# A change to a kernel

A Trainium2 kernel in Tile. Each change is traced through the code before it is run; then its result is given, and at the end why.

## The inputs

From the reference program:

~~~python
D_MODEL = 2048
BATCH = 1
SEQ = 256
DEPTH = 1
D_MIX = D_MODEL
D_MLSTM = D_MIX // 2
D_HGRN = D_MIX - D_MLSTM
M_HEADS = 4
M_DV = D_MLSTM // M_HEADS
M_DQK = M_DV // 2
H_HEADS = 8
H_DH = D_HGRN // H_HEADS
CONV_W = 4
CHUNK = 64
D_FF = int(math.ceil(8 * D_MODEL / 3 / 256)) * 256
N_MOD = 6
EPS = 1e-5
DEEPNORM_ALPHA = (2 * DEPTH) ** 0.25
DEEPNORM_BETA = (8 * DEPTH) ** -0.25
IN_COLS = (2 * M_HEADS * M_DQK,
           D_MLSTM,
           D_MLSTM,
           M_HEADS,
           M_HEADS,
           D_HGRN,
           D_HGRN,
           D_HGRN,
           D_HGRN)
D_IN = sum(IN_COLS)
SPLIT_IDX = tuple(int(s) for s in np.cumsum(IN_COLS)[:-1])
kernel_name = "hymba_mlstm_hgrn2_deepnorm_adaln"
_first_inputs = setup_inputs
_narrow_inputs = setup_inputs
~~~

The reference program's inputs, by name, type and shape:

~~~text
x: float32 [1, 256, 2048]
c: float32 [1, 2048]
w_mod: float32 [1, 2048, 12288]
b_mod: float32 [1, 12288]
w_in: float32 [1, 2048, 7176]
conv_w: float32 [1, 4, 1024]
conv_b: float32 [1, 1024]
b_igate: float32 [1, 4]
b_fgate: float32 [1, 4]
mlstm_norm_w: float32 [1, 1024]
hgrn_norm_w: float32 [1, 1024]
lb_logits: float32 [1, 1024]
w_out: float32 [1, 2048, 2048]
ln1_g: float32 [1, 2048]
ln1_b: float32 [1, 2048]
w_gate: float32 [1, 2048, 5632]
w_up: float32 [1, 2048, 5632]
w_down: float32 [1, 5632, 2048]
ln2_g: float32 [1, 2048]
ln2_b: float32 [1, 2048]
~~~

## The kernel

This version passes the check below. Parts that the changes do not touch are left out, as marked.

~~~python
import concourse.bass as bass
from concourse import mybir
F32 = mybir.dt.float32
F32R = mybir.dt.float32r
U8 = mybir.dt.uint8
AF = mybir.ActivationFunctionType
ALU = mybir.AluOpType
P = 128
T = 256
D = 2048
KT = D // P
DFF = 5632
FB = DFF // P
ALPHA = 2.0 ** 0.25
EPS = 1e-5
LEVELS = (2, 4, 8, 16, 32)
SECT = {"fq": 3080, "qk": 0, "i": 5128, "g": 6152, "v": 1024, "o": 2048}
GROUP_TILES = [("fq", 0), ("fq", 1), ("fq", 2), ("fq", 3), ("qk", 0), ("qk", 1), ("g", 0), ("g", 1), ("i", 0), ("i", 1), ("v", 0), ("v", 1)]
LATE = ("o",)
NG = 4
KG = KT // NG
PK = {}
_at = 0
for _n, _w in (("bmod", 96), ("cw", 32), ("cb", 8), ("mn", 8), ("hn", 8), ("lb", 8), ("l1g", 16), ("l1b", 16), ("l2g", 16), ("l2b", 16), ("big", 1), ("bfg", 1), ("c", 16)):
    PK[_n] = (_at, _at + _w)
    _at += _w
NPK = _at
NCST = 576
NMK = 384
PE_SECT = ()
DVE_SECT = ()
RATE = (0.3, 1.5, 1)
CFG = dict(big=12, med=9, wr=5, mr=3, wh=3, wl=3, s5=3, t=4)
def win_plan():
    plan = []
    for k in range(KG):
        for c in range(2):
            plan.append((k, 1, SECT["fq"] + 1024 * c, 1024))
    def four(k0, s, c0):
        if s in "iv":
            plan.extend([(k0, 2, c0, 512), (k0 + 2, 2, c0, 512)])
        else:
            plan.extend([(k0, 4, c0, 256), (k0, 4, c0 + 256, 256)])
    for g in range(NG):
        for s, i in GROUP_TILES[4 if g == 0 else 0 :]:
            four(g * KG, s, SECT[s] + 512 * i)
    for s in LATE:
        for i in range(2):
            for g in range(NG):
                four(g * KG, s, SECT[s] + 512 * i)
    return plan
def build(nc, tc, d):
    from contextlib import ExitStack
    with ExitStack() as ctx:
        cst = ctx.enter_context(tc.tile_pool(name="cst", bufs=1))
        wr = ctx.enter_context(tc.tile_pool(name="wr", bufs=CFG["wr"]))
        wh = ctx.enter_context(tc.tile_pool(name="wh", bufs=CFG["wh"]))
        wl = ctx.enter_context(tc.tile_pool(name="wl", bufs=CFG["wl"]))
        mr = ctx.enter_context(tc.tile_pool(name="mr", bufs=CFG["mr"]))
        big = ctx.enter_context(tc.tile_pool(name="big", bufs=CFG["big"]))
        med = ctx.enter_context(tc.tile_pool(name="med", bufs=CFG["med"]))
        sm = ctx.enter_context(tc.tile_pool(name="sm", bufs=2))
        psp = ctx.enter_context(tc.tile_pool(name="psp", bufs=8, space=bass.MemoryType.PSUM))
        cnt = [0]
        def A(dt=F32, n=2048, name="a"):
            cnt[0] += 1
            return big.tile([P, n], dt, tag="a", name=f"{name}{cnt[0]}")
        def M(n=1024, name="m"):
            cnt[0] += 1
            return med.tile([P, n], F32, tag="m", name=f"{name}{cnt[0]}")
        def ps():
            cnt[0] += 1
            return psp.tile([P, 512], F32, tag="ps", name=f"ps{cnt[0]}")
        def S(n, tag, p=P, bufs=None, dt=F32):
            cnt[0] += 1
            kw = {} if bufs is None else {"bufs": bufs}
            return sm.tile([p, n], dt, tag=tag, name=f"{tag}{cnt[0]}", **kw)
        sets = {AF.Exp: "natural_log_exp_and_others", AF.Ln: "natural_log_exp_and_others", AF.Silu: "silu_and_others", AF.Sigmoid: "sigmoid_and_others"}
        table = {"set": None, "load": None, "used": []}
        order = mybir.DependencyInfo(mybir.DependencyClass.NoSync, mybir.DependencyReason.DATA)
        def use_set(f):
            if table["set"] == sets[f]:
                return
            load = nc.scalar.preload_act_table_set(sets[f]).ins
            for i in table["used"]:
                tc.add_manual_dep(load, i.name, order, reason="table")
            table.update(set=sets[f], load=load, used=[])
        def act(out, in_, f, **kw):
            if f in sets:
                use_set(f)
            i = nc.scalar.activation(out, in_, f, **kw).ins
            if f in sets:
                tc.add_manual_dep(i, table["load"].name, order, reason="table")
                table["used"].append(i)
        tt = nc.vector.tensor_tensor
        ts = nc.vector.tensor_scalar
        stt = nc.vector.scalar_tensor_tensor
        mm = nc.tensor.matmul
        cb = A(name="cb")
        crow = M(name="crow")
        nc.sync.dma_start(crow[0:1], d["c"][:, 0:1024])
        nc.sync.dma_start(crow[64:65], d["c"][:, 1024:2048])
        pk = cst.tile([P, NPK], F32, name="pk")
        nc.sync.dma_start(pk, d["pk"])
        kc = cst.tile([P, NCST], F32, name="kc")
        mk = cst.tile([P, NMK], U8, name="mk")
        def pc(n, i=0, w=1):
            return pk[:, PK[n][0] + i : PK[n][0] + i + w]
        ident = kc[:, 0:128]
        eps = cst.tile([P, 1], F32, name="eps")
        nc.gpsimd.memset(eps, EPS)
        ones = {}
        for n in (128, 256, 768, 2048):
            ones[n] = cst.tile([P, P], F32, name=f"ones{n}")
            nc.gpsimd.memset(ones[n], 1.0 / n)
        one = cst.tile([P, P], F32, name="one1")
        nc.gpsimd.memset(one, 1.0)
        for i in range(4):
            o = ps()
            p0 = 64 * (i // 2)
            mm(o, one[p0 : p0 + 1, :], crow[p0 : p0 + 1, 512 * (i % 2) : 512 * (i % 2) + 512], start=True, stop=True)
            act(cb[:, 512 * i : 512 * i + 512], o, AF.Silu)
        init = cst.tile([P, 96], F32, name="init")
        nc.vector.tensor_copy(init, pc("bmod", 0, 96))
        for s in (1, 2, 4, 5):
            ts(init[:, 16 * s : 16 * s + 16], pc("bmod", 16 * s, 16), 1.0, None, ALU.add)
        ca = cst.tile([P, 16], F32, name="ca")
        act(ca, pc("c", 0, 16), AF.Silu)
        modc = cst.tile([P, 96], F32, name="modc")
        def mod(j):
            a = S(1, "ma", bufs=4)
            for w in range(2):
                t = mr.tile([P, 1024], F32, tag="m", name=f"m{j}_{w}")
                nc.sync.dma_start(t, d["wmod"][2 * j + w])
                i0, o = (init[:, j : j + 1], a) if w == 0 else (a, modc[:, j : j + 1])
                nc.vector.tensor_tensor_reduce(t, t, cb[:, 1024 * w : 1024 * w + 1024], 1.0, i0, ALU.mult, ALU.add, o)
                yield
        def run(gen):
            for _ in gen:
                pass
        def mod_pe(i, s):
            acc = psp.tile([P, 512], F32, tag="ps", name=f"mp{s}")
            for k in range(KT):
                for w in range(2):
                    t = mr.tile([P, 1024], F32, tag="m", name=f"mk{s}_{k}_{w}")
                    nc.sync.dma_start(t, d["wmk"][2 * (KT * i + k) + w])
                    for j in range(4):
                        q = slice(32 * j, 32 * j + 32)
                        mm(acc[q, T * w : T * w + T], ca[:, k : k + 1].broadcast_to([P, 32]), t[:, T * j : T * j + T], start=k == 0 and w == 0, stop=k == KT - 1, tile_position=(0, 32 * j), skip_group_check=True)
                    if k < KT - 1 or w == 0:
                        yield
            row = S(512, "s5", bufs=CFG["s5"])
            act(row, acc, AF.Copy)
            o = ps()
            for j in range(4):
                nc.tensor.transpose(o[:, P * j : P * j + P], row[:, P * j : P * j + P], ident)
            for w in range(2):
                for e in range(2):
                    c = slice(16 * s + 8 * w + e, 16 * s + 8 * w + 8, 2)
                    a = P * (2 * w + e)
                    tt(modc[:, c], o[:, a : a + P : 32], init[:, c], ALU.add)
            yield
        def col(s, k):
            return modc[:, 16 * s + k : 16 * s + k + 1]
        def wtile(src, n=2048, cut=1024):
            for a in range(0, n, cut):
                m = min(cut, n - a)
                cnt[0] += 1
                r = wr.tile([P, 1024], F32, tag="w", name=f"wr{cnt[0]}")
                nc.sync.dma_start(r[:, :m], src[a // cut][:, :m])
                h = wh.tile([P, 1024], F32R, tag="h", name=f"wh{cnt[0]}")
                act(h[:, :m], r[:, :m], AF.Copy)
                l = wl.tile([P, 1024], F32R, tag="l", name=f"wl{cnt[0]}")
                tt(l[:, :m], r[:, :m], h[:, :m].bitcast(F32), ALU.subtract)
                yield h, l
        def split(hi, lo, src):
            act(hi, src, AF.Copy)
            tt(lo, src, hi.bitcast(F32), ALU.subtract)
        def pair(n):
            return [A(F32R, name=f"{n}h{i}") for i in range(2)], [A(F32R, name=f"{n}l{i}") for i in range(2)]
        def kt(tiles, k):
            t = tiles[k // 8]
            return t[:, (k % 8) * T : (k % 8) * T + T]
        def gB(banks, h, l, nk, n, uh, ul, k0, first, last):
            for b in range(n // P):
                o = banks[b // 2][:, (b % 2) * T : (b % 2) * T + T]
                for k in range(nk):
                    wsl = slice(k * n + b * P, k * n + b * P + P)
                    st = first and k == 0 and b % 2 == 0
                    en = last and k == nk - 1
                    mm(o, h[:, wsl], kt(uh, k0 + k), start=st, stop=False, skip_group_check=True)
                    mm(o, h[:, wsl], kt(ul, k0 + k), start=False, stop=False, skip_group_check=True)
                    mm(o, l[:, wsl], kt(uh, k0 + k), start=False, stop=en, skip_group_check=True)
        def gA(banks, h, l, nk, n, uh, ul, k0, first, last):
            for t in range(2):
                o = banks[t][:, :n]
                for k in range(nk):
                    w = slice(k * n, k * n + n)
                    a = kt(uh, k0 + k)[:, t * P : t * P + P]
                    b = kt(ul, k0 + k)[:, t * P : t * P + P]
                    mm(o, a, h[:, w], start=first and k == 0, stop=False, skip_group_check=True)
                    mm(o, a, l[:, w], start=False, stop=False, skip_group_check=True)
                    mm(o, b, h[:, w], start=False, stop=last and k == nk - 1, skip_group_check=True)
        uh, ul = pair("u")
        xt = {}
        def make_u(k):
            u = S(T, "t", bufs=CFG["t"])
            if k % 4 == 0:
                xt["t"] = M(name="xT")
                nc.sync.dma_start(xt["t"], d["x"][k // 4])
            act(u, xt["t"][:, (k % 4) * T : (k % 4) * T + T], AF.Identity, scale=col(1, k), bias=col(0, k))
            split(kt(uh, k), kt(ul, k), u)
        acc = {"q": A(name="q"), "f": A(name="f"), "i": A(name="i"), "g": A(name="g"), "qk": A(name="qk"), "v": A(name="v")}
        def evac(g, s, i, b):
            if s == "fq":
                o = acc["q" if i < 4 else "f"][:, (i % 4) * 512 : (i % 4) * 512 + 512]
            elif s in "iv":
                o = acc[s][:, i[1] * 1024 + i[0] * 512 : i[1] * 1024 + i[0] * 512 + 512]
            else:
                o = acc[s][:, i * 512 : i * 512 + 512]
            if g == 0:
                act(o, b, AF.Copy)
            else:
                tt(o, b, o, ALU.add)
        wi = [0]
        def next_win():
            i = wi[0]
            wi[0] += 1
            return wtile(d["win"][i])
# ... lines 230 to 243 left out
        def four(s, banks, k0, first, last):
            for c, (h, l) in enumerate(next_win()):
                if s in "iv":
                    gA(banks, h, l, 2, 512, uh, ul, k0 + 2 * c, first and c == 0, last and c == 1)
                else:
                    gB(banks[c : c + 1], h, l, 4, 256, uh, ul, k0, first, last)
                yield c
        def group_tile(g, s, i):
            banks = [ps(), ps()]
            for c in four(s, banks, g * KG, True, True):
                if s not in "iv":
                    evac(g, s, 2 * i + c, banks[c])
                yield
            if s in "iv":
                for j in range(2):
                    evac(g, s, (i, j), banks[j])
        def full_k(s, i, out):
            banks = [ps(), ps()]
            for g in range(NG):
                for _ in four(s, banks, g * KG, g == 0, g == NG - 1):
                    yield
            for j, b in enumerate(banks):
                if s == "v":
                    act(out[:, j * 1024 + i * 512 : j * 1024 + i * 512 + 512], b, AF.Copy)
                else:
                    act(out[:, i * 1024 + j * 512 : i * 1024 + j * 512 + 512], b, AF.Copy)
        def kgroup(g):
            todo = []
            if g < NG - 1:
                for k in range((g + 1) * KG, (g + 2) * KG):
                    todo += [mod(16 + k), mod(k), k]
            tiles = GROUP_TILES[4:] if g == 0 else GROUP_TILES
            n, done, total = 0, 0, 5 * KG if todo else 0
            def more(upto):
                nonlocal done
                while done < upto:
                    if isinstance(todo[0], int):
                        make_u(todo.pop(0))
                        done += 1
                    elif next(todo[0], 0) is None:
                        done += 1
                    else:
                        todo.pop(0)
            for s, i in tiles:
                for _ in group_tile(g, s, i):
                    n += 1
                    more(total * n // (2 * len(tiles)))
                    yield s, i
        for g in range(NG - 1):
            run(kgroup(g))
        def v3(t, h=8):
            return t.rearrange("p (h t) -> p h t", h=h)
        lbt = S(32, "lbt", bufs=1)
        lb, lnm = lbt[:, 16:24], lbt[:, 24:32]
        yy = {}
        def lower_bound():
            e, pr = lbt[:, 0:8], lbt[:, 8:16]
            tt(e, pc("lb", 0, 8), pc("lb", 0, 8), ALU.subtract)
            act(e, e, AF.Exp)
            nc.vector.reciprocal(pr, e)
            tt(pr, pr, e, ALU.mult)
            tt(lb, pr, pr, ALU.subtract)
            act(lnm, lb, AF.Ln, scale=-1.0, bias=1.0)
        def hgrn(hf):
            W = 1024
            hs = slice(hf * W, hf * W + W)
            q, f, gg, iv = acc["q"][:, hs], acc["f"][:, hs], acc["g"][:, hs], acc["i"]
            t1 = M(name="t1")
            act(t1, f, AF.Abs)
            act(t1, t1, AF.Exp, scale=-1.0)
            act(t1, t1, AF.Ln, bias=1.0)
            ls = M(name="ls")
            stt(ls, f, 0.0, t1, ALU.min, ALU.subtract)
            t2 = M(name="t2")
            ts(t2, f, -1.0, 80.0, ALU.mult, ALU.min)
            act(t2, t2, AF.Exp)
            for h in range(4):
                sl = slice(h * T, h * T + T)
                act(t2[:, sl], t2[:, sl], AF.Ln, scale=lb[:, 4 * hf + h : 4 * hf + h + 1], bias=1.0)
            yield
            lf = M(name="lf")
            tt(lf, ls, t2, ALU.add)
            b = M(name="b")
            nc.vector.tensor_tensor_scan(b, rm, lf, 0.0, ALU.mult, ALU.add)
            yield
            for h in range(4):
                sl = slice(h * T, h * T + T)
                stt(ls[:, sl], ls[:, sl], lnm[:, 4 * hf + h : 4 * hf + h + 1], f[:, sl], ALU.add, ALU.subtract)
            kb = M(name="kb")
            tt(kb, ls, b, ALU.subtract)
            act(ls, ls, AF.Exp)
            kk = ls
            yield
            act(lf, lf, AF.Exp)
            tt(lf, q, lf, ALU.mult)
            yield
            cm = S(512, "cm", bufs=1)
            def blocks(l, r):
                o = ps()
                for i in range(8):
                    for j in range(2):
                        c = slice(i * P + 64 * j, i * P + 64 * j + 64)
                        mm(o[64 * j : 64 * j + 64, 64 * i : 64 * i + 64], l[:, c], r[:, c], start=True, stop=True, tile_position=(0, 64 * j), skip_group_check=True)
                return o
            def bc(ap):
                return ap.rearrange("p (o t) -> p o t", o=1).broadcast_to([P, 8, 64])
            c3 = cm.rearrange("p (i t) -> p i t", t=64)
            o = blocks(kk, q)
            tt(c3, o.rearrange("p (i t) -> p i t", t=64), bc(kc[:, 128:192]), ALU.mult)
            def merge(o, li):
                nc.vector.copy_predicated(c3, bc(mk[:, 64 * li : 64 * li + 64]), o.rearrange("p (i t) -> p i t", t=64))
            merge(blocks(kk, lf), 0)
            yield
            for li, c in enumerate(LEVELS):
                w = M(name="lv")
                n = W // (2 * c)
                def v(t, two, lo=0, hi=c):
                    return t.rearrange("p (n two c) -> p n two c", two=2, c=c)[:, :, two, lo:hi]
                ref = v(b, 0, c - 1, c).broadcast_to([P, n, c])
                tt(v(w, 0), v(kb, 0), ref, ALU.add)
                tt(v(w, 1), v(b, 1), ref, ALU.subtract)
                act(w, w, AF.Exp)
                tt(v(w, 1), v(w, 1), v(q, 1), ALU.mult)
                merge(blocks(w, w), li + 1)
                if c == 32:
                    AT = [M(768, name="AT") for _ in range(2)]
                    A4 = [t.rearrange("p (h s t) -> p h s t", h=2, s=3) for t in AT]
                    c4 = cm.rearrange("p (g h s t) -> p g h s t", g=2, h=2, s=2)
                    for e in range(2):
                        nc.gpsimd.memset(AT[e], 0.0)
                        for j in range(2):
                            pr = slice(64 * j, 64 * j + 64)
                            act(A4[e][pr, :, 0:3:2, 64 * j : 64 * j + 64], c4[pr, e], AF.Copy)
                yield
            ke = M(name="ke")
            qe = M(name="qe")
            c4 = lambda t: t.rearrange("p (h c t) -> p h c t", h=4, c=4)
            for c in range(3):
                tt(c4(ke)[:, :, c, :], c4(kb)[:, :, c, :], c4(b)[:, :, c, 63:64].broadcast_to([P, 4, 64]), ALU.add)
            act(c4(ke)[:, :, 0:3, :], c4(ke)[:, :, 0:3, :], AF.Exp)
            act(c4(qe)[:, :, 1:4, :], c4(b)[:, :, 1:4, :], AF.Exp)
            e3 = S(8, "eb").rearrange("p (h c) -> p h c", h=4)
            nc.vector.tensor_copy(e3, c4(qe)[:, :, 1:3, 63])
            tt(c4(qe)[:, :, 1:4, :], c4(qe)[:, :, 1:4, :], c4(q)[:, :, 1:4, :], ALU.mult)
            yield
            o = ps()
            for i in range(8):
                a = i * P
                mm(o[0:64, 64 * i : 64 * i + 64], ke[:, a : a + 64], qe[:, a + 64 : a + 128], start=True, stop=True, skip_group_check=True)
            for e in range(2):
                act(A4[e][0:64, :, 0:3:2, 64:128], o[0:64, T * e : T * e + T].rearrange("p (h s t) -> p h s t", h=2, s=2), AF.Copy)
            tt(c4(ke)[:, :, 0, :], c4(ke)[:, :, 0, :], e3[:, :, 0:1].broadcast_to([P, 4, 64]), ALU.mult)
            tt(c4(qe)[:, :, 3, :], c4(qe)[:, :, 3, :], e3[:, :, 1:2].broadcast_to([P, 4, 64]), ALU.mult)
            o = ps()
            for i in range(4):
                a = i * T
                mm(o[:, P * i : P * i + P], ke[:, a : a + P], qe[:, a + P : a + T], start=True, stop=True, skip_group_check=True)
            for e in range(2):
                act(A4[e][:, :, 1, :], o[:, T * e : T * e + T].rearrange("p (h t) -> p h t", h=2), AF.Copy)
            yield
            for hp in range(2):
                o = ps()
                for j in range(2):
                    h = 2 * hp + j
                    vc = (4 * hf + h) * P
                    mm(o[:, j * T : j * T + T], iv[:, vc : vc + P], AT[hp][:, j * 384 : j * 384 + 256], start=j == 0, stop=False, skip_group_check=True)
                    mm(o[:, j * T + P : j * T + T], iv[:, 1024 + vc : 1024 + vc + P], AT[hp][:, j * 384 + 256 : j * 384 + 384], start=False, stop=True, skip_group_check=True)
                sq = S(512, "s5", bufs=CFG["s5"])
                act(sq, o, AF.Square)
                m = ps()
                mm(m, ones[128], sq, start=True, stop=True)
                rs = S(512, "s5", bufs=CFG["s5"])
# ... lines 416 to 423 left out
        def gates():
            raw = M(576, name="wg")
            nc.sync.dma_start(raw, d["wg"])
            h = wh.tile([P, 1024], F32R, tag="h", name="wgh")[:, :576]
            l = wl.tile([P, 1024], F32R, tag="l", name="wgl")[:, :576]
            split(h, l, raw)
            o = ps()
            for k in range(KT):
                w = slice(36 * k, 36 * k + 36)
                mm(o[:36, :T], h[:, w], kt(uh, k), start=k == 0, stop=False, skip_group_check=True)
                mm(o[:36, :T], h[:, w], kt(ul, k), start=False, stop=False, skip_group_check=True)
                mm(o[:36, :T], l[:, w], kt(uh, k), start=False, stop=k == KT - 1, skip_group_check=True)
            r0, r1 = M(name="grow")[:4], M(name="grow")[:4]
            row = lambda i: (r0 if i < 4 else r1)[:, (i % 4) * T : (i % 4) * T + T]
            act(row(0), o[:4, :T], AF.Identity, bias=pc("big")[:4])
            act(row(1), o[32:36, :T], AF.Identity, bias=pc("bfg")[32:36])
            act(row(2), row(1), AF.Abs)
            act(row(2), row(2), AF.Exp, scale=-1.0)
            act(row(2), row(2), AF.Ln, bias=1.0)
            stt(row(1), row(1), 0.0, row(2), ALU.min, ALU.subtract)
            nc.gpsimd.memset(row(3), 1.0)
            nc.vector.tensor_tensor_scan(row(4), row(3), row(1), 0.0, ALU.mult, ALU.add)
            tt(row(0), row(0), row(4), ALU.subtract)
            nc.vector.tensor_tensor_scan(row(5), row(3), row(0), 0.0, ALU.mult, ALU.max)
            tt(row(4), row(4), row(5), ALU.add)
            ts(row(6), row(5), -1.0, None, ALU.mult)
            act(row(7), row(4), AF.Exp, scale=-1.0)
            o = ps()
            for t in range(2):
                nc.tensor.transpose(o[:, 4 * t : 4 * t + 4], row(0)[:, t * P : t * P + P], ident[:4, :4])
            a = S(8, "acol", bufs=1)
            act(a, o[:, :8], AF.Copy)
            gt["a"], gt["rows"] = a, r1[:, 2 * T : 4 * T]
        def conv():
            x = acc["qk"]
            for b in range(8):
                o = b * T
                y = S(T, "t", bufs=CFG["t"])
                act(y, x[:, o : o + T], AF.Identity, scale=pc("cw", 24 + b), bias=pc("cb", b))
                for j in (2, 1, 0):
                    s = 3 - j
                    stt(y[:, s:], x[:, o : o + T - s], pc("cw", 8 * j + b), y[:, s:], ALU.mult, ALU.add)
                act(x[:, o : o + T], y, AF.Silu)
                if b % 2:
                    yield
        def mlstm_p():
            qk = acc["qk"]
            gt["pr"] = A(name="pr")
            for h in range(4):
                q = qk[:, h * T : h * T + T]
                k = qk[:, 1024 + h * T : 1024 + h * T + T]
                pr = gt["pr"][:, 384 * h : 384 * h + 384]
                bm = ps()
                mm(bm[:, :T], ident[:4, h : h + 1].broadcast_to([4, P]), gt["rows"][:, :T], start=True, stop=True)
                tt(pr[:, 0:T], bm[:, 0:T], kc[:, 192 : 192 + T], ALU.add)
                tt(pr[:, T:], bm[:, P:T], kc[:, 192 + T : 192 + T + P], ALU.add)
                act(pr[:, 0:T], pr[:, 0:T], AF.Exp, bias=gt["a"][:, h : h + 1])
                act(pr[:, T:], pr[:, T:], AF.Exp, bias=gt["a"][:, 4 + h : 5 + h])
                s = ps()
                mm(s[:, 0:T], k[:, 0:P], q, start=True, stop=True, skip_group_check=True)
                mm(s[:, T : T + P], k[:, P:T], q[:, P:T], start=True, stop=True, skip_group_check=True)
                stt(pr, s[:, :384], P ** -0.5, pr, ALU.mult, ALU.mult)
                yield
        def b2(ap):
            return ap.rearrange("p (o t) -> p o t", o=1).broadcast_to([P, 2, T])
        def d3(t):
            return t.rearrange("p (o t) -> p o t", o=2)
        def mlstm_n():
            gt["hm"] = acc["qk"]
            for h in range(4):
                pr = gt["pr"][:, 384 * h : 384 * h + 384]
                hh = gt["hm"][:, 512 * h : 512 * h + 512]
                dn = ps()
                mm(dn[:, 0:T], one, pr[:, 0:T], start=True, stop=False, skip_group_check=True)
                mm(dn[:, P:T], one, pr[:, T : T + P], start=False, stop=True, skip_group_check=True)
                mm(dn[:, T:], ident[:4, h : h + 1].broadcast_to([4, P]), gt["rows"][:, T:], start=False, stop=True, skip_group_check=True)
                nm = ps()
                for j in range(2):
                    c = h * T + j * P
                    mm(nm[:, j * T : j * T + T], V[:, c : c + P], pr[:, 0:T], start=j == 0, stop=False, skip_group_check=True)
                    mm(nm[:, j * T + P : j * T + T], V[:, 1024 + c : 1024 + c + P], pr[:, T : T + P], start=False, stop=True, skip_group_check=True)
                em = S(T, "t", bufs=CFG["t"])
                act(em, dn[:, 0:T], AF.Abs)
                tt(em, dn[:, T:], em, ALU.max)
                nc.vector.reciprocal(em, em)
                tt(d3(hh), d3(nm), b2(em), ALU.mult)
                yield
                mu = ps()
                mm(mu[:, :T], ones[256], hh[:, :T], start=True, stop=False, skip_group_check=True)
                mm(mu[:, :T], ones[256], hh[:, T:], start=False, stop=True, skip_group_check=True)
                tt(d3(hh), d3(hh), b2(mu[:, :T]), ALU.subtract)
                sq = S(512, "s5", bufs=CFG["s5"])
                act(sq, hh, AF.Square)
                mm(mu[:, T:], ones[256], sq[:, :T], start=False, stop=False, skip_group_check=True)
                mm(mu[:, T:], ones[256], sq[:, T:], start=False, stop=True, skip_group_check=True)
                rs = S(T, "t", bufs=CFG["t"])
                act(rs, mu[:, T:], AF.Ln, bias=eps)
                act(rs, rs, AF.Exp, scale=-0.5)
                tt(d3(hh), d3(hh), b2(rs), ALU.mult)
                yield
        def hgrn_f():
            yy["h1"], yy["l1"] = A(F32R, name="yh"), A(F32R, name="yl")
            for i in range(0, 2048, 512):
                split(yy["h1"][:, i : i + 512], yy["l1"][:, i : i + 512], acc["q"][:, i : i + 512])
        def mlstm_f():
            yy["h0"], yy["l0"] = A(F32R, name="yh"), A(F32R, name="yl")
            for b in range(8):
                o = slice(b * T, b * T + T)
                stt(gt["hm"][:, o], gt["hm"][:, o], pc("mn", b), O[:, o], ALU.mult, ALU.mult)
                if b % 2:
                    o = slice(b * T - T, b * T + T)
                    split(yy["h0"][:, o], yy["l0"][:, o], gt["hm"][:, o])
        def step(gen):
            return next(gen, 0) is None
        from itertools import chain
        gt["x"] = 0
        rm = M(name="rm")
        nc.gpsimd.memset(rm, 1.0)
        nc.gpsimd.memset(rm.rearrange("p (c t) -> p c t", t=64)[:, :, 0:1], 0.0)
        modq = chain(*[mod_pe(PE_SECT.index(s), s) if s in PE_SECT else chain(*[mod(16 * s + k) for k in range(16)]) for s in (2, 4)])
        credit = [0.0]
        def mods_some(a):
            credit[0] += a
            while credit[0] >= 1:
                credit[0] -= 1
                next(modq, 0)
        hg = chain(hgrn(0), hgrn(1))
        def ml_early():
            yield from mlstm_p()
        me = ml_early()
        for s, i in kgroup(NG - 1):
            mods_some(RATE[0])
            if s == "qk" and "silu" not in gt:
                gt["silu"] = 1
                act(acc["q"], acc["q"], AF.Silu)
                lower_bound()
                gates()
            if s != "fq":
                step(hg)
            if s == "i" and "silu" in gt:
                del gt["silu"]
                for _ in conv():
                    pass
                act(acc["g"], acc["g"], AF.Silu)
            if s in "iv":
                step(me)
        V = acc["v"]
        while step(me):
            pass
        mn = mlstm_n()
        O = A(name="o")
# ... lines 575 to 588 left out
        def next_wo():
            i = wo[0]
            wo[0] += 1
            return wtile(d["wo"][i])
# ... lines 593 to 598 left out
        def b8(ap, n=8):
            return ap.rearrange("p (o t) -> p o t", o=1).broadcast_to([P, n, T])
        class Norm:
            def __init__(self, z, base, gcol, dve):
                self.z, self.base, self.gcol, self.dve = z, base, gcol, dve
                self.todo = []
                self.n = 0
# ... lines 606 to 617 left out
            def tick(self):
                for f in self.todo:
                    f()
                self.todo = []
            def total(self, o, n, tiles, first=True, last=True):
                if self.dve and len(tiles) > 2:
                    a = S(T, "t", bufs=CFG["t"])
                    tt(a, tiles[0], tiles[1], ALU.add)
                    for t in tiles[2:]:
                        tt(a, a, t, ALU.add)
                    tiles = [a]
                for i, t in enumerate(tiles):
                    mm(o, ones[n], t, start=first and i == 0, stop=last and i == len(tiles) - 1, skip_group_check=True)
            def shift(self):
                s = ps()
                self.total(s[:, :T], 768, [kt(self.z, k) for k in range(6)])
                self.sh = M(T, name="nsh")
                act(self.sh, s[:, :T], AF.Copy)
            def shifted(self):
                for t in (self.z[0], self.base[1]):
                    for i in range(0, 2048, 512):
                        v = v3(t[:, i : i + 512], 2)
                        tt(v, v, b8(self.sh, 2), ALU.subtract)
            def sums(self, b):
# ... lines 642 to 668 left out
                for i, x in enumerate(two + qs):
                    mm(self.ss[:, :T], ones[2048], x, start=(b == 0 or self.dve) and i == 0, stop=b == 14 and x is qs[1], skip_group_check=True)
            def done(self):
                mu = M(T, name="nmu")
                act(mu, self.mu[:, :T], AF.Copy)
                rs = M(T, name="nrs")
                act(rs, self.mu[:, :T], AF.Square)
                tt(rs, self.ss[:, :T], rs, ALU.subtract)
                act(rs, rs, AF.Ln, bias=eps)
                act(rs, rs, AF.Exp, scale=-0.5)
                return mu, rs
# ... lines 680 to 692 left out
        mu, rs = n1.done()
        use_set(AF.Silu)
        u2h, u2l = pair("w")
        sc = cst.tile([P, 64], F32, name="sc")
# ... lines 697 to 700 left out
        ts(Ag, pc("l1g", 0, 16), ALPHA, None, ALU.mult)
        ts(Ab, pc("l1b", 0, 16), ALPHA, None, ALU.mult)
        def make_u2(k):
            run(mod(48 + k))
            zk = kt(z, k)
            tt(zk, zk, mu, ALU.subtract)
            tt(zk, zk, rs, ALU.mult)
            u = S(T, "t", bufs=CFG["t"])
            act(u, zk, AF.Identity, scale=Ac[:, k : k + 1], bias=col(3, k))
            split(kt(u2h, k), kt(u2l, k), u)
        HB = FB // 2
        mods = list(range(80, 96))
        n2 = None
        wd = 0
        for half in range(2):
            hh = [A(F32R, name="hh") for _ in range(3)]
            hl = [A(F32R, name="hl") for _ in range(3)]
            def swi(j, bank):
                s = S(T, "t", bufs=CFG["t"])
                act(s, bank[:, 0:T], AF.Silu)
                tt(s, s, bank[:, T : 2 * T], ALU.mult)
                split(kt(hh, j), kt(hl, j), s)
            j0 = 0
            if half == 0:
                j0 = 8
                banks = [ps() for _ in range(8)]
                for k in range(KT):
                    make_u2(k)
                    for w, (h, l) in enumerate(wtile(d["wf"][k])):
                        for j in range(8):
                            o = banks[j][:, w * T : w * T + T]
# ... lines 732 to 772 left out
        mu, rs = n2.done()
        for k in range(0, KT, 2):
# ... lines 775 to 779 left out
            for j in range(2):
                act(o[:, j * T : j * T + T], zz[:, j * T : j * T + T], AF.Identity, scale=pc("l2g", k + j), bias=pc("l2b", k + j))
            nc.sync.dma_start(d["out"][:, k * T : k * T + 512], o)
def lay(x, c, w_mod, b_mod, w_in, conv_w, conv_b, b_igate, b_fgate, mlstm_norm_w, hgrn_norm_w, lb_logits, w_out, ln1_g, ln1_b, w_gate, w_up, w_down, ln2_g, ln2_b):
    import numpy as np
    def tile(w, k0, nk, c0, n):
        return w[k0 * P : (k0 + nk) * P, c0 : c0 + n].reshape(nk, P, n).transpose(1, 0, 2).reshape(P, nk * n)
    def cols(v):
        return v.reshape(-1, P).T
    def few(v, at):
        return np.concatenate([np.zeros((at, 1), np.float32), v.reshape(-1, 1), np.zeros((P - at - v.size, 1), np.float32)])
    wm, wi, wo, wg, wu, wd = w_mod[0], w_in[0], w_out[0], w_gate[0], w_up[0], w_down[0]
    a = {}
    a["c"] = c.reshape(1, D)
    a["wmod"] = np.ascontiguousarray(wm.T).reshape(96, P, 2, 1024).transpose(0, 2, 1, 3).reshape(192, P, 1024)
    a["wmk"] = np.concatenate([wm[:, s * D : s * D + D].reshape(KT, P, 2, 1024).transpose(0, 2, 1, 3).reshape(2 * KT, P, 1024) for s in PE_SECT] or [wm[:1, :1].reshape(1, 1, 1)])
    a["x"] = x[0].T.reshape(4, 4, P, T).transpose(0, 2, 1, 3).reshape(4, P, 1024)
    a["pk"] = np.concatenate(
        [cols(b_mod), cols(conv_w), cols(conv_b), cols(mlstm_norm_w), cols(hgrn_norm_w), cols(lb_logits), cols(ln1_g), cols(ln1_b), cols(ln2_g), cols(ln2_b), few(b_igate, 0), few(b_fgate, 32), cols(c)],
        axis=1,
    )
    pl = win_plan()
    a["win"] = np.stack([np.concatenate([tile(wi, *p), tile(wi, *q)], axis=1) for p, q in zip(pl[::2], pl[1::2])])
    z = np.zeros((D, 28), np.float32)
    a["wg"] = tile(np.concatenate([wi[:, 3072:3076], z, wi[:, 3076:3080]], axis=1), 0, KT, 0, 36)
    a["wo"] = np.stack([tile(wo, 8 - 8 * part, 8, 1024 * half + 256 * i, 256) for half in range(2) for part in range(2) for i in range(4)])
    a["wf"] = np.stack([np.concatenate([tile(wg, k, 1, 0, 1024), tile(wu, k, 1, 0, 1024)], axis=1) for k in range(KT)])
    a["wg2"] = np.stack([tile(w, 0, KT, j * P, P) for j in range(8, FB) for w in (wg, wu)])
    a["wd"] = np.stack([np.concatenate([tile(wd, 22 * half + k0, nk, j * P, 256)] + [np.zeros((P, 512), np.float32)] * (nk == 6), axis=1) for half in range(2) for j in range(0, KT, 2) for k0, nk in ((0, 8), (8, 8), (16, 6))])
    kc = np.zeros((P, NCST), np.float32)
    s = np.arange(P)
# ... lines 811 to 816 left out
    mk = np.zeros((P, NMK), np.float32)
# ... lines 818 to 824 left out
def kernel(**inputs):
# ... lines 826 to 831 left out
    d = {k: nc.dram_tensor(f"in_{k}", v.shape, mybir.dt.from_np(v.dtype), kind="ExternalInput").ap() for k, v in arrays.items()}
    d["out"] = nc.dram_tensor("out_0", (P, KT * T), F32, kind="ExternalOutput").ap()
# ... lines 834 to 839 left out
~~~

## The check

Each version is built for the chip and then run in the instruction-level simulator with its race detector on. The run must end, and the outputs must be finite and agree with the reference within bounds. A version can fail by a data race, a semaphore race, a deadlock, NaN or inf, wrong values, a read of memory that it has not written, or a refusal by the build. The simulator fills memory that was never written with NaN and refuses most reads of bytes that still belong to an earlier tile. Tile gives a tile its slot at its first write; tiles of one tag take their slots in the order in which the code first writes them, while other ready work may be reordered; a deadlock over slots is found when the kernel is built.

## Change 1, to the kernel above

~~~diff
--- before.py
+++ after.py
@@ -29,8 +29,8 @@
 NMK = 384
 PE_SECT = ()
 DVE_SECT = ()
-RATE = (0.3, 1.5, 1)
-CFG = dict(big=12, med=9, wr=5, mr=3, wh=3, wl=3, s5=3, t=4)
+RATE = (0.15, 0.75, 0.5)
+CFG = dict(big=11, med=10, wr=4, mr=2, wh=3, wl=3, s5=3, t=4, cm=2)
 def win_plan():
     plan = []
     for k in range(KG):
@@ -96,7 +96,7 @@
         ts = nc.vector.tensor_scalar
         stt = nc.vector.scalar_tensor_tensor
         mm = nc.tensor.matmul
-        cb = A(name="cb")
+        cb = [M(name="cb") for _ in range(2)]
         crow = M(name="crow")
         nc.sync.dma_start(crow[0:1], d["c"][:, 0:1024])
         nc.sync.dma_start(crow[64:65], d["c"][:, 1024:2048])
@@ -119,7 +119,7 @@
             o = ps()
             p0 = 64 * (i // 2)
             mm(o, one[p0 : p0 + 1, :], crow[p0 : p0 + 1, 512 * (i % 2) : 512 * (i % 2) + 512], start=True, stop=True)
-            act(cb[:, 512 * i : 512 * i + 512], o, AF.Silu)
+            act(cb[i // 2][:, 512 * (i % 2) : 512 * (i % 2) + 512], o, AF.Silu)
         init = cst.tile([P, 96], F32, name="init")
         nc.vector.tensor_copy(init, pc("bmod", 0, 96))
         for s in (1, 2, 4, 5):
@@ -129,36 +129,33 @@
         modc = cst.tile([P, 96], F32, name="modc")
         def mod(j):
             a = S(1, "ma", bufs=4)
+            t = mr.tile([P, 2048], F32, tag="m", name=f"m{j}")
+            nc.sync.dma_start(t, d["wmod"][j])
             for w in range(2):
-                t = mr.tile([P, 1024], F32, tag="m", name=f"m{j}_{w}")
-                nc.sync.dma_start(t, d["wmod"][2 * j + w])
                 i0, o = (init[:, j : j + 1], a) if w == 0 else (a, modc[:, j : j + 1])
-                nc.vector.tensor_tensor_reduce(t, t, cb[:, 1024 * w : 1024 * w + 1024], 1.0, i0, ALU.mult, ALU.add, o)
-                yield
+                x = t[:, 1024 * w : 1024 * w + 1024]
+                nc.vector.tensor_tensor_reduce(x, x, cb[w], 1.0, i0, ALU.mult, ALU.add, o)
+            yield
         def run(gen):
             for _ in gen:
                 pass
         def mod_pe(i, s):
             acc = psp.tile([P, 512], F32, tag="ps", name=f"mp{s}")
             for k in range(KT):
-                for w in range(2):
-                    t = mr.tile([P, 1024], F32, tag="m", name=f"mk{s}_{k}_{w}")
-                    nc.sync.dma_start(t, d["wmk"][2 * (KT * i + k) + w])
-                    for j in range(4):
-                        q = slice(32 * j, 32 * j + 32)
-                        mm(acc[q, T * w : T * w + T], ca[:, k : k + 1].broadcast_to([P, 32]), t[:, T * j : T * j + T], start=k == 0 and w == 0, stop=k == KT - 1, tile_position=(0, 32 * j), skip_group_check=True)
-                    if k < KT - 1 or w == 0:
-                        yield
+                t = mr.tile([P, 2048], F32, tag="m", name=f"mk{s}_{k}")
+                nc.sync.dma_start(t, d["wmk"][KT * i + k])
+                for j in range(4):
+                    mm(acc[32 * j : 32 * j + 32, :], ca[:, k : k + 1].broadcast_to([P, 32]), t[:, 512 * j : 512 * j + 512], start=k == 0, stop=k == KT - 1, tile_position=(0, 32 * j), skip_group_check=True)
+                if k < KT - 1:
+                    yield
             row = S(512, "s5", bufs=CFG["s5"])
             act(row, acc, AF.Copy)
             o = ps()
             for j in range(4):
                 nc.tensor.transpose(o[:, P * j : P * j + P], row[:, P * j : P * j + P], ident)
-            for w in range(2):
-                for e in range(2):
-                    c = slice(16 * s + 8 * w + e, 16 * s + 8 * w + 8, 2)
-                    a = P * (2 * w + e)
-                    tt(modc[:, c], o[:, a : a + P : 32], init[:, c], ALU.add)
+            for j in range(4):
+                c = slice(16 * s + j, 16 * s + 16, 4)
+                tt(modc[:, c], o[:, P * j : P * j + P : 32], init[:, c], ALU.add)
             yield
         def col(s, k):
             return modc[:, 16 * s + k : 16 * s + k + 1]
@@ -273,7 +270,7 @@
                 for k in range((g + 1) * KG, (g + 2) * KG):
                     todo += [mod(16 + k), mod(k), k]
             tiles = GROUP_TILES[4:] if g == 0 else GROUP_TILES
-            n, done, total = 0, 0, 5 * KG if todo else 0
+            n, done, total = 0, 0, 3 * KG if todo else 0
             def more(upto):
                 nonlocal done
                 while done < upto:
@@ -294,7 +291,7 @@
         def v3(t, h=8):
             return t.rearrange("p (h t) -> p h t", h=h)
         lbt = S(32, "lbt", bufs=1)
-        lb, lnm = lbt[:, 16:24], lbt[:, 24:32]
+        lb, oml = lbt[:, 16:24], lbt[:, 24:32]
         yy = {}
         def lower_bound():
             e, pr = lbt[:, 0:8], lbt[:, 8:16]
@@ -303,68 +300,54 @@
             nc.vector.reciprocal(pr, e)
             tt(pr, pr, e, ALU.mult)
             tt(lb, pr, pr, ALU.subtract)
-            act(lnm, lb, AF.Ln, scale=-1.0, bias=1.0)
+            ts(oml, lb, -1.0, 1.0, ALU.mult, ALU.add)
         def hgrn(hf):
             W = 1024
             hs = slice(hf * W, hf * W + W)
             q, f, gg, iv = acc["q"][:, hs], acc["f"][:, hs], acc["g"][:, hs], acc["i"]
-            t1 = M(name="t1")
-            act(t1, f, AF.Abs)
-            act(t1, t1, AF.Exp, scale=-1.0)
-            act(t1, t1, AF.Ln, bias=1.0)
-            ls = M(name="ls")
-            stt(ls, f, 0.0, t1, ALU.min, ALU.subtract)
-            t2 = M(name="t2")
-            ts(t2, f, -1.0, 80.0, ALU.mult, ALU.min)
-            act(t2, t2, AF.Exp)
+            kk = M(name="kk")
+            act(kk, f, AF.Sigmoid, scale=-1.0)
+            act(f, f, AF.Sigmoid)
             for h in range(4):
                 sl = slice(h * T, h * T + T)
-                act(t2[:, sl], t2[:, sl], AF.Ln, scale=lb[:, 4 * hf + h : 4 * hf + h + 1], bias=1.0)
+                g = 4 * hf + h
+                ts(f[:, sl], f[:, sl], oml[:, g : g + 1], lb[:, g : g + 1], ALU.mult, ALU.add)
+                ts(kk[:, sl], kk[:, sl], oml[:, g : g + 1], None, ALU.mult)
             yield
-            lf = M(name="lf")
-            tt(lf, ls, t2, ALU.add)
-            b = M(name="b")
-            nc.vector.tensor_tensor_scan(b, rm, lf, 0.0, ALU.mult, ALU.add)
-            yield
-            for h in range(4):
-                sl = slice(h * T, h * T + T)
-                stt(ls[:, sl], ls[:, sl], lnm[:, 4 * hf + h : 4 * hf + h + 1], f[:, sl], ALU.add, ALU.subtract)
-            kb = M(name="kb")
-            tt(kb, ls, b, ALU.subtract)
-            act(ls, ls, AF.Exp)
-            kk = ls
-            yield
-            act(lf, lf, AF.Exp)
-            tt(lf, q, lf, ALU.mult)
-            yield
-            cm = S(512, "cm", bufs=1)
+            cm = S(512, "cm", bufs=CFG["cm"])
             def blocks(l, r):
                 o = ps()
                 for i in range(8):
                     for j in range(2):
                         c = slice(i * P + 64 * j, i * P + 64 * j + 64)
                         mm(o[64 * j : 64 * j + 64, 64 * i : 64 * i + 64], l[:, c], r[:, c], start=True, stop=True, tile_position=(0, 64 * j), skip_group_check=True)
-                return o
+                return o.rearrange("p (i t) -> p i t", t=64)
             def bc(ap):
                 return ap.rearrange("p (o t) -> p o t", o=1).broadcast_to([P, 8, 64])
             c3 = cm.rearrange("p (i t) -> p i t", t=64)
-            o = blocks(kk, q)
-            tt(c3, o.rearrange("p (i t) -> p i t", t=64), bc(kc[:, 128:192]), ALU.mult)
-            def merge(o, li):
-                nc.vector.copy_predicated(c3, bc(mk[:, 64 * li : 64 * li + 64]), o.rearrange("p (i t) -> p i t", t=64))
-            merge(blocks(kk, lf), 0)
-            yield
-            for li, c in enumerate(LEVELS):
-                w = M(name="lv")
+            tt(c3, blocks(kk, q), bc(kc[:, 128:192]), ALU.mult)
+            G = q
+            tt(G, q, f, ALU.mult)
+            AT = A4 = None
+            for li, c in enumerate((1, 2, 4, 8, 16, 32, 64)):
+                if c < 64:
+                    nc.vector.copy_predicated(c3, bc(mk[:, 64 * li : 64 * li + 64]), blocks(kk, G))
+                else:
+                    o = ps()
+                    for i in range(8):
+                        a = i * P
+                        mm(o[0:64, 64 * i : 64 * i + 64], kk[:, a : a + 64], G[:, a + 64 : a + 128], start=True, stop=True, skip_group_check=True)
+                    for e in range(2):
+                        act(A4[e][0:64, :, 0:3:2, 64:128], o[0:64, T * e : T * e + T].rearrange("p (h s t) -> p h s t", h=2, s=2), AF.Copy)
                 n = W // (2 * c)
-                def v(t, two, lo=0, hi=c):
-                    return t.rearrange("p (n two c) -> p n two c", two=2, c=c)[:, :, two, lo:hi]
-                ref = v(b, 0, c - 1, c).broadcast_to([P, n, c])
-                tt(v(w, 0), v(kb, 0), ref, ALU.add)
-                tt(v(w, 1), v(b, 1), ref, ALU.subtract)
-                act(w, w, AF.Exp)
-                tt(v(w, 1), v(w, 1), v(q, 1), ALU.mult)
-                merge(blocks(w, w), li + 1)
+                d3 = f.rearrange("p (n two c) -> p n two c", two=2, c=c)[:, :, :, 0]
+                k4 = kk.rearrange("p (n two c) -> p n two c", two=2, c=c)
+                g4 = G.rearrange("p (n two c) -> p n two c", two=2, c=c)
+                tt(k4[:, :, 0, :], k4[:, :, 0, :], d3[:, :, 1:2].broadcast_to([P, n, c]), ALU.mult)
+                tt(g4[:, :, 1, :], g4[:, :, 1, :], d3[:, :, 0:1].broadcast_to([P, n, c]), ALU.mult)
+                if c < 64:
+                    tt(d3[:, :, 0], d3[:, :, 0], d3[:, :, 1], ALU.mult)
+                yield
                 if c == 32:
                     AT = [M(768, name="AT") for _ in range(2)]
                     A4 = [t.rearrange("p (h s t) -> p h s t", h=2, s=3) for t in AT]
@@ -374,30 +357,10 @@
                         for j in range(2):
                             pr = slice(64 * j, 64 * j + 64)
                             act(A4[e][pr, :, 0:3:2, 64 * j : 64 * j + 64], c4[pr, e], AF.Copy)
-                yield
-            ke = M(name="ke")
-            qe = M(name="qe")
-            c4 = lambda t: t.rearrange("p (h c t) -> p h c t", h=4, c=4)
-            for c in range(3):
-                tt(c4(ke)[:, :, c, :], c4(kb)[:, :, c, :], c4(b)[:, :, c, 63:64].broadcast_to([P, 4, 64]), ALU.add)
-            act(c4(ke)[:, :, 0:3, :], c4(ke)[:, :, 0:3, :], AF.Exp)
-            act(c4(qe)[:, :, 1:4, :], c4(b)[:, :, 1:4, :], AF.Exp)
-            e3 = S(8, "eb").rearrange("p (h c) -> p h c", h=4)
-            nc.vector.tensor_copy(e3, c4(qe)[:, :, 1:3, 63])
-            tt(c4(qe)[:, :, 1:4, :], c4(qe)[:, :, 1:4, :], c4(q)[:, :, 1:4, :], ALU.mult)
-            yield
-            o = ps()
-            for i in range(8):
-                a = i * P
-                mm(o[0:64, 64 * i : 64 * i + 64], ke[:, a : a + 64], qe[:, a + 64 : a + 128], start=True, stop=True, skip_group_check=True)
-            for e in range(2):
-                act(A4[e][0:64, :, 0:3:2, 64:128], o[0:64, T * e : T * e + T].rearrange("p (h s t) -> p h s t", h=2, s=2), AF.Copy)
-            tt(c4(ke)[:, :, 0, :], c4(ke)[:, :, 0, :], e3[:, :, 0:1].broadcast_to([P, 4, 64]), ALU.mult)
-            tt(c4(qe)[:, :, 3, :], c4(qe)[:, :, 3, :], e3[:, :, 1:2].broadcast_to([P, 4, 64]), ALU.mult)
             o = ps()
             for i in range(4):
                 a = i * T
-                mm(o[:, P * i : P * i + P], ke[:, a : a + P], qe[:, a + P : a + T], start=True, stop=True, skip_group_check=True)
+                mm(o[:, P * i : P * i + P], kk[:, a : a + P], G[:, a + P : a + T], start=True, stop=True, skip_group_check=True)
             for e in range(2):
                 act(A4[e][:, :, 1, :], o[:, T * e : T * e + T].rearrange("p (h t) -> p h t", h=2), AF.Copy)
             yield
@@ -505,8 +468,8 @@
                 em = S(T, "t", bufs=CFG["t"])
                 act(em, dn[:, 0:T], AF.Abs)
                 tt(em, dn[:, T:], em, ALU.max)
-                nc.vector.reciprocal(em, em)
-                tt(d3(hh), d3(nm), b2(em), ALU.mult)
+                act(em, em, AF.Square)
+                act(hh, nm, AF.Copy)
                 yield
                 mu = ps()
                 mm(mu[:, :T], ones[256], hh[:, :T], start=True, stop=False, skip_group_check=True)
@@ -517,7 +480,8 @@
                 mm(mu[:, T:], ones[256], sq[:, :T], start=False, stop=False, skip_group_check=True)
                 mm(mu[:, T:], ones[256], sq[:, T:], start=False, stop=True, skip_group_check=True)
                 rs = S(T, "t", bufs=CFG["t"])
-                act(rs, mu[:, T:], AF.Ln, bias=eps)
+                stt(rs, em, EPS, mu[:, T:], ALU.mult, ALU.add)
+                act(rs, rs, AF.Ln)
                 act(rs, rs, AF.Exp, scale=-0.5)
                 tt(d3(hh), d3(hh), b2(rs), ALU.mult)
                 yield
@@ -537,9 +501,6 @@
             return next(gen, 0) is None
         from itertools import chain
         gt["x"] = 0
-        rm = M(name="rm")
-        nc.gpsimd.memset(rm, 1.0)
-        nc.gpsimd.memset(rm.rearrange("p (c t) -> p c t", t=64)[:, :, 0:1], 0.0)
         modq = chain(*[mod_pe(PE_SECT.index(s), s) if s in PE_SECT else chain(*[mod(16 * s + k) for k in range(16)]) for s in (2, 4)])
         credit = [0.0]
         def mods_some(a):
@@ -547,7 +508,13 @@
             while credit[0] >= 1:
                 credit[0] -= 1
                 next(modq, 0)
-        hg = chain(hgrn(0), hgrn(1))
+        def both(a, b):
+            for _ in a:
+                yield
+                next(b, 0)
+                yield
+            yield from b
+        hg = both(hgrn(0), hgrn(1))
         def ml_early():
             yield from mlstm_p()
         me = ml_early()
@@ -557,6 +524,8 @@
                 gt["silu"] = 1
                 act(acc["q"], acc["q"], AF.Silu)
                 lower_bound()
+                step(hg)
+                step(hg)
                 gates()
             if s != "fq":
                 step(hg)
@@ -791,8 +760,8 @@
     wm, wi, wo, wg, wu, wd = w_mod[0], w_in[0], w_out[0], w_gate[0], w_up[0], w_down[0]
     a = {}
     a["c"] = c.reshape(1, D)
-    a["wmod"] = np.ascontiguousarray(wm.T).reshape(96, P, 2, 1024).transpose(0, 2, 1, 3).reshape(192, P, 1024)
-    a["wmk"] = np.concatenate([wm[:, s * D : s * D + D].reshape(KT, P, 2, 1024).transpose(0, 2, 1, 3).reshape(2 * KT, P, 1024) for s in PE_SECT] or [wm[:1, :1].reshape(1, 1, 1)])
+    a["wmod"] = np.ascontiguousarray(wm.T).reshape(96, P, D)
+    a["wmk"] = np.concatenate([wm[:, s * D : s * D + D].reshape(KT, P, D) for s in PE_SECT] or [wm[:1, :1].reshape(1, 1, 1)])
     a["x"] = x[0].T.reshape(4, 4, P, T).transpose(0, 2, 1, 3).reshape(4, P, 1024)
     a["pk"] = np.concatenate(
         [cols(b_mod), cols(conv_w), cols(conv_b), cols(mlstm_norm_w), cols(hgrn_norm_w), cols(lb_logits), cols(ln1_g), cols(ln1_b), cols(ln2_g), cols(ln2_b), few(b_igate, 0), few(b_fgate, 32), cols(c)],
~~~

### Trace

1. The hunks, in order.
 - `RATE` is halved. `CFG`: big 12→11, med 9→10, wr 5→4, mr 3→2, new `cm=2`.
 - `cb` becomes two `M` tiles of [128, 1024], and the Silu writes go to `cb[i // 2]`.
 - `mod` loads one [128, 2048] tile, reduces two halves and yields once.
 - `mod_pe` is rewritten; `total` in `kgroup` becomes `3 * KG`.
 - `lnm` becomes `oml`.
 - `hgrn` uses products instead of logs: `kk`, `f` and `G = q` are updated in place.
 - `mlstm_n` drops the reciprocal and folds `em` squared into the epsilon.
 - `rm` is removed; `both` interleaves the two halves, with two extra steps before `gates()`.
 - `wmod` and `wmk` are laid out at full width.

2. Space per partition. big −8192, med +4096, wr −4096, mr from 3·4096 to 2·8192 = +4096, cm +2048. The sum is −2048 bytes, and the `eb` tag is gone too, so the total shrinks.

3. Who writes `cb`? For i = 0, 1 the code fills `cb[0]` columns 0–511 and 512–1023 from `crow[0:1]`; i = 2, 3 fill `cb[1]` from `crow[64:65]`. In `mod`, w = 0 reads columns 0–1023 of `t` with `cb[0]`, and w = 1 the rest with `cb[1]`. `d["wmod"][j]` is [128, 2048] from `reshape(96, P, D)`: row j·128+p of the transpose, as before. The chain `init` → `a` → `modc` is intact.

4. Does the `mod` count agree with `more`? Per k the list is `mod(16 + k), mod(k), k`: one yield, one yield, one `make_u`, so 3·4 = 12 for KG = 4. An exhausted generator gives 0 and is popped without counting. At the last n, `upto` is 12 and every k of the next group is made. `mod_pe` is never called, since `PE_SECT = ()`, and `wmk` takes its `or` branch.

5. `mods_some`: `modq` now has 32 yields where it had 64, and the credit is halved with it. The final draining is in left-out lines and is not guessed at.

6. Step order of `hg`. `both` runs half 0 on odd steps and half 1 on even ones. Each half yields once after the sigmoids, seven times over the levels and once after the 128-wide block: nine printed yields. At the first `qk` yield, steps 1 and 2 run both sigmoid segments, then `gates()`, then step 3. The group gives 4 yields each for qk, g, i and v, so its end is step 18.

7. Could a half read `acc["i"]` before group 3 adds its share? `mm(..., iv[:, vc : vc + P], AT[hp]...)` is in segment 10, hence step 19 for half 0 and 20 for half 1, after the loop over `kgroup(NG - 1)` has ended. The evacuations of i and v are done. `q` and `f` are final after the eighth `fq` yield, and Silu on q precedes `step(hg)`.

8. The recurrence. The needed pair value is k_s · q_t · product of f over s < r ≤ t. At c = 1, `kk` is k, `G` is q·f. For c, `kk` must carry f from s+1 to its block end and `G` from its block start to t.
 - c = 1: n = 512, `d3` is [128, 512, 2]. The even `kk` is multiplied by the odd f, the odd `G` by the even f, then the even f becomes the pair product.
 - c = 8: n = 64, element 0 of each 8-block holds that block's product, written by the c = 4 update. The first half of each 16 takes the second's product, the second half the first's.
 - c = 64: n = 8, a pair is 128 columns and stays inside one 256-column head; no product update is needed.
 The update of `d3[:, :, 0]` stands after both reads. The diagonal `blocks(kk, q)` stands before `tt(G, q, f, ...)`, and Tile orders that write after the matmuls' reads.

9. Masks: `li` 0–5 for c = 1..32 reads columns 0–383 of `mk`, which is NMK. Level 0 uses k_s·q_t·f_t, the same quantity the old merge 0 used. The mask contents are left out but unchanged.

10. Is `A4` set before c = 64 uses it? At c = 32 the loop yields and then makes `AT`, memsets and copies from `cm`; only then does the c = 64 trip write `A4[e][0:64, :, 0:3:2, 64:128]`. The 128-wide block then writes section 1. The later matmuls read t and section ranges that the memset covered.

11. Values of the gate: `lb` is pr − pr = 0 and `oml` = 1, so f is sigmoid(f) and `kk` sigmoid(−f). Products only fall toward 0, with no log of zero. `AF.Sigmoid` has an entry in `sets`, so `use_set` loads it; the Trainium skill warns that a function missing from the active set gives wrong values, and this load with its manual orders closes that.

12. `mlstm_n`: nm = h·em, so its mean and deviation scale by em and its variance by em². `stt(rs, em, EPS, mu[:, T:], ...)` gives em²(var + EPS), and the rsqrt times nm − mean gives the old value. em is at least exp(−m), and its square likely stays ordinary. `nm` is written over all 512 columns before `act(hh, nm, AF.Copy)`. One PSUM input for the `stt` is legal by the skill's PSUM page.

13. Tag "m" of med, 10 slots: `cb` 2 until the last `mod`; `kk` 2; `gates` adds the raw tile and two rows, 7 in all; raw and `r0` go free, `r1` stays. The four `AT` then make 2+2+1+4 = 9. This fits, and `xT` tiles were finished with group 2. Later users get 8 beside `cb`; Norm's printed ones are `nsh`, `nmu` and `nrs`. Other users are left out.

14. Tag "a", 11 slots: u takes 4, acc 6, `pr` 1. `O` needs a freed one. The last read of `f` is the c = 64 level, step 16, inside the group loop, so its slot frees before `O` and without depending on it. Earlier `cb` held the twelfth, so later phases see the same 11.

15. Tag "cm" has two slots for two live halves. Tag "t": `em` now lives across one yield. Trouble would need four other "t" tiles first written between it and `rs`; no printed caller on that path (hgrn, full_k) makes any, though the driver of `mn` is partly left out.

16. mr with 2 slots: each tile is freed by two vector reductions that depend only on `cb` and `init`, so a waiting load on the sync queue does not wait on a later one.

17. Forecast. No fault was found. The riskiest new access is the in-place `f`/`G`/`kk` recurrence with both halves interleaved; the ordering in step 8 and the step-19 read of `iv` close it. What remains open is the med slots and the "t" tag in left-out lines. A pass is expected.

Verdict before the run: it passes the check (chance of passing: 80 in 100).

### Result

The version deadlocked.

~~~text
DeadlockException: Deadlock detected!
Tile hl477_5535 (needed by I-7949, InstTensorTensor from kernel.py::175) is waiting for a slot of tag 'a' of pool 'big' (bufs=11); all of that tag's slots are held by hh472_5530, hh473_5531, hh474_5532, hl475_5533, hl476_5534, wh0468_5520, wh1469_5521, wl0470_5522, wl1471_5523, z395_4380, z396_4381.
Tile t651_8449 (needed by I-8450, InstActivation from kernel.py::91) is waiting for a slot of tag 't' of pool 'sm' (bufs=4); all of that tag's slots are held by t627_7945, t633_8071, t639_8197, t645_8323.
Tile wh671_8904 (needed by I-8905, InstActivation from kernel.py::91) is waiting for a slot of tag 'h' of pool 'wh' (bufs=3); all of that tag's slots are held by wh663_8703, wh664_8733, wh670_8874.
Tile wr676_9013 (needed by I-9014, InstDMACopy from kernel.py::167) is waiting for a slot of tag 'w' of pool 'wr' (bufs=4); all of that tag's slots are held by wr671_8902, wr673_8923, wr674_8953, wr675_8983.
If the tiles on a line above must be live at the same time, raise bufs= for their tag or give some of them another tag.
  line 803, in kernel: with tile.TileContext(nc) as tc:
~~~

## Trying a fix

The first line names pool `big`, tag "a": the low tile hl477 waits while three `hh`, two `hl`, four `u2h`/`u2l` tiles (named wh, wl) and two `z` fill all 11 slots. Each half needs 3 + 3 + 4 + 2 = 12. Step 14 is wrong: the old single `cb` tile returned its slot after the last `mod`, so this phase had 12. Change 1 moved `cb` to `med` and set `big=11`, the fault. The lines for tags t, h and w are likely the queue behind it.

A repair can supply a twelfth 8192-byte place. `big=12` costs 6144 bytes more than the old kernel, whose printed tiles nearly fill the usable 208 KiB. `mr`, now 8192 bytes per slot, likely falls idle after the last `mod`; the third `hl` fits there.

~~~diff
--- before.py
+++ after.py
@@ -684,5 +684,5 @@
         for half in range(2):
             hh = [A(F32R, name="hh") for _ in range(3)]
-            hl = [A(F32R, name="hl") for _ in range(3)]
+            hl = [A(F32R, name="hl") for _ in range(2)] + [mr.tile([P, 2048], F32R, tag="m", name=f"hl{half}")]
             def swi(j, bank):
                 s = S(T, "t", bufs=CFG["t"])
~~~

Tag "a" then needs 3 + 2 + 4 + 2 = 11, and no pool grows. In the old kernel the third `hl` could only take the slot of `cb`, so every `mod` stood before it; `mr` should then be idle. Its two slots serve one `hl` per half, and any leftover load would keep the other slot in half 0. The left-out lines of that phase, `med` late on and the new gate arithmetic, not yet run, remain the risk. Chance of passing: 77 in 100.

The patched version passed the check.

The run bears out the shortage, and the patch cures the fault for the check; nothing was run on a chip. Demand on `big` falls to eleven with all of change 1 kept. What it gives up is one `mr` slot per half, so any modulation load still to come would have less room. That `mr` is idle by then was a guess at left-out lines: "every `mod` stood before it" follows for the run order, not the code order.

## Why change 1 failed

The deciding rule is the message's: one slot per live tile, and a tile waits until a holder's last use is done. In the failing build none of the holders could be released, because, in left-out lines, the blocks still to come likely need the `w` tiles and the down projection likely needs `hh`, `hl` and `z`.

On a chip. The build stops while the instructions are being ordered, so no program exists and nothing reaches a chip.

The trace in hindsight. Step 14 counted tag `a` only up to `O`. The FFN was never counted, though the lines that make its tiles are printed: `pair("w")`, `hh = [A(F32R, name="hh") for _ in range(3)]` and the matching `hl`, beside the two `z` tiles that `kt(z, k)` implies. `HB = FB // 2` gives 22 blocks of 256 columns, so the third tile of each list is first written at block 16, late in the phase.

Step 17 then named the med slots and tag `t` as the open risks. Tag `t` does appear in the message, but in what is likely the backlog of `swi`, not in the `em` path that step 15 examined. Step 15's count there is one too many: `em` and three other live "t" tiles already fill the four slots, so `rs` would have to wait for one of those three. The byte sum in step 2, −2048, and the step numbers in 6 and 7 recount correctly. It was that sum that left no room to restore `big=12` unpaid, so the patched version borrows a slot of `mr`. The 6144 bytes named with the patch leave out the dropped `eb` tag, 64 bytes, which does not alter that.

To carry over. When a change lowers a pool's `bufs` because one tile moved out, recount the live tiles of that tag in every later phase, since the moved tile may have freed its slot before the phase with the greatest demand.
